# A change to a kernel

A Trainium2 kernel in raw Bass. Each change is traced through the code before it is run; then its result is given, and at the end why.

## The inputs

From the reference program:

~~~python
D_MODEL = 1024
BATCH = 1
SEQ = 256
DEPTH = 1
GRID_W = 64
CTX_LEN = 256
HEAD_DIM = 64
N_Q_HEADS = 8
N_KV_HEADS = 2
Q_GROUP = N_Q_HEADS // N_KV_HEADS
ATT_Q_W = N_Q_HEADS * HEAD_DIM
ATT_KV_W = N_KV_HEADS * HEAD_DIM
Q_BLOCK = 128
ROPE_THETA = 10000.0
ROPE_AXIS_DIM = HEAD_DIM // 2
HY_W = D_MODEL // 4
HY_ORDER = 2
HY_SHORT = 3
HY_BANDS = 16
HY_EMB = 2 * HY_BANDS + 1
HY_FFN = 64
HY_DECAY_TARGET = 1e-2
HY_DECAY_SHORT_PCT = 0.3
HY_DECAY_LONG_PCT = 1.5
FN_GROUPS = 4
FN_GROUP_W = D_MODEL // 16
FN_W = FN_GROUPS * FN_GROUP_W
MIX_W = ATT_Q_W + HY_W + FN_W
N_BRANCH = 3
OFF_Q = 0
OFF_K = OFF_Q + ATT_Q_W
OFF_V = OFF_K + ATT_KV_W
OFF_HY = OFF_V + ATT_KV_W
OFF_FN = OFF_HY + (HY_ORDER + 1) * HY_W
OFF_GATE = OFF_FN + FN_W
IN_W = OFF_GATE + N_BRANCH * D_MODEL
N_EXPERTS = 16
EXPERT_FF = 2 * D_MODEL
CAPACITY_FACTOR = 2
EPS = 1e-6
DEPTH_2 = 2
PLE_DIM = 256
D_MIX = D_MODEL
MLA_HEADS = 8
MLA_NOPE = 64
MLA_ROPE = 32
MLA_V = 64
Q_LORA = 256
KV_LORA = 128
def setup_inputs(seed=0):
    out = dict(first_inputs(seed))
    for name, value in second_inputs(seed + 1).items():
        if name != "x":
            out[name + "_2"] = value
    return out
def setup_inputs(seed=0):
    import zlib
    import numpy as np
    out = dict(_drawn_inputs(seed))
    spreads = {}
    factors = {'norm1_g': 5.089,
     'norm2_g': 5.782,
     'q_gain': 8.0,
     'k_gain': 8.0,
     'hy_short_b': 6.568,
     'hy_f_b1': 5.246,
     'hy_f_b2': 4.217,
     'hy_f_freq': 8.0,
     'q_norm_2': 7.341,
     'kv_norm_2': 3.752,
     'group_out_norm_2': 3.273}
    for name, (base, spread) in spreads.items():
        noise = np.random.default_rng([zlib.crc32(name.encode()), seed]).standard_normal(out[name].shape)
        drawn = base * np.exp(spread * noise) if base else spread * noise
        out[name] = jnp.asarray(drawn.astype(out[name].dtype))
    for name, factor in factors.items():
        out[name] = (out[name] * factor).astype(out[name].dtype)
    return out
~~~

## The kernel

This version passes the check below. Parts that the changes do not touch are left out, as marked.

~~~python
import math
from contextlib import ExitStack
import numpy as np
import concourse.bass as bass
from concourse import mybir
EPS = 1e-6
TAU = 2.0 * math.pi
C1 = 6.28125
C2 = float(np.float32(round((TAU - C1) * 2.0**21) / 2.0**21))
C3 = float(np.float32(TAU - C1 - C2))
MAGIC = 12582912.0
SLOTS = 6
class Queue:
    def __init__(self, engine, sem, chained):
        self.engine, self.sem, self.chained, self.n, self.seen = engine, sem, chained, 0, {}
    def wait(self, *marks):
        for mark in marks:
# ... lines 18 to 20 left out
    def do(self, fn, *marks, mark=True):
        self.wait(*marks)
        if self.chained:
            self.wait((self.sem, self.n))
        instruction = fn(self.engine)
# ... lines 26 to 30 left out
def program(nc, D, out):
# ... lines 32 to 37 left out
    with ctx:
        scope = [ctx]
        def sb(name, shape, dt=f32):
            return scope[-1].enter_context(nc.sbuf_tensor(name, shape, dt))
# ... lines 42 to 44 left out
        dve = Queue(nc.vector, sem("s_dve"), True)
        act = Queue(nc.scalar, sem("s_act"), True)
        pool = Queue(nc.gpsimd, sem("s_pool"), True)
        s_out = sem("s_out")
        PS = ctx.enter_context(nc.psum_tensor("PS", [128, 8, 512], f32))
        ring = sb("ring", [128, SLOTS, 2048])
        XN = sb("XN", [128, 2, 1024])
        T1 = sb("T1", [128, 1024])
        T2 = sb("T2", [128, 1024])
        SS = sb("SS", [128, 2, 512])
        stat = sb("stat", [128, 96])
# ... lines 56 to 62 left out
        def const(name, t=None):
            d = D[name]
            if t is None:
                t = sb("c_" + name, list(d.shape), d.dtype)
            s = sem("l_" + name)
# ... lines 68 to 100 stand in the diff
            def __init__(self, src, shape):
                self.n = len(items)
                self.src = src
                self.free = None
# ... lines 105 to 107 left out
                self.dst = flat if len(shape) == 1 else flat.rearrange("p (a b) -> p a b", a=shape[0])
                self.ap = self.dst
                self.mark = (s_ring[slot], 16 * (self.n // SLOTS + 1))
                items.append(self)
        def item(name, i, shape=None):
            src = D[name][i]
            return Item(src, list(src.shape[1:]) if shape is None else shape)
        XT = sb("XT", [128, 8, 256])
# ... lines 116 to 126 stand in the diff
        AT = sb("AT", [128, 2, 512])
        def V(fn, *w):
            return dve.do(fn, *w)
        def A(fn, *w):
            return act.do(fn, *w)
        def G(fn, *w):
            return pool.do(fn, *w)
        def mm(o, l, r, start, stop, *w, mark=False, skip=False):
            return pe.do(lambda e: e.matmul(o, l, r, start=start, stop=stop, skip_group_check=skip),
                         *w, mark=mark)
        def tr(o, i, *w, mark=False):
            n = i.shape[0]
            return pe.do(lambda e: e.transpose(o, i, ident[0:n, 0:n]), *w, mark=mark)
        free = [[] for _ in range(8)]
        def take(b):
            pe.wait(*free[b])
            free[b] = []
        def copy(q, o, i, *w):
            if q is act:
                return A(lambda e: e.activation(o, i, ACT.Copy), *w)
            return V(lambda e: e.tensor_copy(o, i), *w)
# ... lines 148 to 156 left out
        def rstd(col, n, width, after, scale=1.0):
# ... lines 158 to 166 left out
        def normalise(src, *w, o=None):
            o = XN if o is None else o
            for m in range(2):
                a = A(lambda e, m=m: e.activation(T1[:, :], src[:, m, :], ACT.Square,
                                                  accum_out=stat[:, m:m + 1]), *w)
            r = rstd(0, 2, 1024, a)
            v = V(lambda e: e.tensor_scalar(o[:, 0, :], src[:, 0, :], stat[:, 0:1], None, ALU.mult), *w)
            a = A(lambda e: e.activation(o[:, 1, :], src[:, 1, :], ACT.Copy, scale=stat[:, 1:2]), r)
            return v, a
        def turned(src, dst, n, banks, marks, sc=None, sh=None, extra=()):
            done = []
            for k0 in range(0, n, 2):
                b = banks[(k0 // 2) % len(banks)]
                take(b)
                ks = range(k0, min(k0 + 2, n))
                for k in ks:
                    for m in range(2):
                        t = tr(PS[:, b, (k % 2) * 256 + m * 128:(k % 2) * 256 + m * 128 + 128],
                               src[:, m, k * 128:k * 128 + 128], l_id, *marks, mark=(k == ks[-1] and m == 1))
                for k in ks:
                    o, i = dst[:, k, :], PS[:, b, (k % 2) * 256:(k % 2) * 256 + 256]
                    q = (dve, act)[(k0 // 2) % 2]
                    if sc is None:
                        d = copy(q, o, i, t, *extra)
                    else:
                        d = affine(q, o, i, sc(k), None if sh is None else sh(k), t, *extra)
                    free[b].append(d)
                done.append(d)
# ... lines 195 to 260 stand in the diff
            take(b)
            for m in range(2):
                for k in range(8):
                    kv_last = mm(PS[:, b, m * 256:m * 256 + 256], src[:, k, m * 128:m * 128 + 128],
                                 it.ap[:, k, :], k == 0, k == 7, it.mark, *mk, mark=(k == 7))
        it.free = kv_last
        take(6)
        take(7)
        wq = [item("wq", 0), item("wq", 1)]
        for m in range(2):
            for k in range(8):
                w = wq[k // 4]
# ... lines 273 to 278 stand in the diff
                                                  src(m), ACT.Square), *w)
                a = V(lambda e, m=m: e.tensor_reduce(stat[:, col + m * nh:col + m * nh + nh],
                                                     T1[:, 0:nh * hd].rearrange("p (h d) -> p h d", h=nh), X, ALU.add), a)
                act.wait(a)
            r = rstd(col, 2 * nh, hd, a, scale)
            for m in range(2):
                V(lambda e, m=m: e.tensor_tensor(
                    o(m), src(m), stat[:, col + m * nh:col + m * nh + nh].unsqueeze(2).to_broadcast([128, nh, hd]),
                    ALU.mult), *w)
                r = V(lambda e, m=m: e.tensor_tensor(
                    o(m), o(m), gain.unsqueeze(1).to_broadcast([128, nh, hd]), ALU.mult), l_small)
            return r
        def rope(o, m, nh, cos2, sin2, first, second, tmp):
            c = cos2.unsqueeze(1)
            s = sin2.unsqueeze(1)
            hd = cos2.shape[-1]
            t = tmp[:, 0:nh * hd].rearrange("p (h d) -> p h d", h=nh)
            V(lambda e: e.tensor_tensor(first(t), second(o), first(s).to_broadcast([128, nh, hd // 2]), ALU.mult))
# ... lines 297 to 302 stand in the diff
        kv_ps = PS[:, 4:6, :].rearrange("p a (m c) -> p (a m) c", m=2)
        vv = VV[:, :, 0:128]
        d_v = V(lambda e: e.tensor_copy(vv, kv_ps[:, :, 128:256]), kv_last)
        k_ps = lambda t: kv_ps[:, t, 0:128].rearrange("p (h d) -> p h d", h=2)
        head_norm(lambda m: k_ps(m), lambda m: kn[:, m], 2, 64, 0, small[:, 64:128], 1.0, kv_last, d_v)
        d_k = head_norm(lambda m: k_ps(2 + m), lambda m: kn[:, 2 + m], 2, 64, 0, small[:, 64:128], 1.0, kv_last)
        dve.wait(l_ropeA)
        for m in range(2):
            d_k = rope(kn[:, m], m, 2, ropeA[:, m, 0, :], ropeA[:, m, 1, :], even, odd, T2)
# ... lines 312 to 314 left out
        d_q = head_norm(q_ps, lambda m: QK[:, m, :, 0:64], 8, 64, 0, small[:, 0:64], 0.125, q_last)
        free[6] += [d_q]
        free[7] += [d_q]
        for m in range(2):
            d_q = rope(QK[:, m, :, 0:64], m, 8, ropeA[:, m, 0, :], ropeA[:, m, 1, :], even, odd, T2)
        def heads_T(src, dst, nh, hd, mark_in, banks=(0, 1)):
            done = []
            for h2 in range(0, nh, 2):
                b = banks[(h2 // 2) % 2]
                take(b)
                for i in range(2):
                    for m in range(2):
                        t = tr(PS[0:hd, b, i * 256 + m * 128:i * 256 + m * 128 + 128], src(m, h2 + i),
                               l_id, mark_in, mark=(i == 1 and m == 1))
                d = copy((dve, act)[(h2 // 2) % 2], dst[0:hd, h2:h2 + 2, :].rearrange("p a b -> p (a b)"),
                         PS[0:hd, b, :], t)
# ... lines 331 to 336 stand in the diff
        take(1)
        for g in range(2):
            for t4 in range(4):
                t = tr(PS[0:64, g, t4 * 128:t4 * 128 + 128], kn[:, t4, g, :], l_id, d_k, mark=(t4 == 3))
            d = copy((dve, act)[g], kt1[:, g, :], PS[0:64, g, :], t)
            free[g].append(d)
# ... lines 343 to 349 stand in the diff
            st = [dict() for _ in range(n)]
            def scores(g):
                hs, m, w = groups[g]
                b = g % 2
                take(b)
                for i, h in enumerate(hs):
                    t = mm(PS[:, b, i * w:i * w + w], q_of(h, m), k_of(h, w), True, True,
                           *ready, mark=(i == len(hs) - 1))
                src = PS[:, b, :]
                nh = len(hs)
                mask = mask_of(m, w)
                if mask is not None:
                    src = SS[:, b, :]
# ... lines 363 to 378 left out
            def turn(g):
# ... lines 380 to 385 left out
                d = copy((dve, act)[b], PT[:, b, :], PS[:, 2 + b, :], t, st[g - 2].get("p") if g > 1 else None)
                free[2 + b].append(d)
                st[g]["c"] = d
            def values(g):
                hs, m, w = groups[g]
                b = g % 2
                for i, h in enumerate(hs):
                    for kt in range(w // 128):
                        t = mm(PS[:, 4 + m, h * 64:h * 64 + 64],
                               PT[:, b, i * w + kt * 128:i * w + kt * 128 + 128], v_of(h, kt),
                               kt == 0, kt == w // 128 - 1, st[g]["c"], mark=True)
                st[g]["p"] = t
# ... lines 398 to 403 stand in the diff
            last = st[n - 1]["p"]
            V(lambda e: e.reciprocal(den[:, :, :], den[:, :, :]), st[n - 1]["e"])
            for m in range(2):
                d = V(lambda e, m=m: e.tensor_tensor(
                    AT[:, m, :].rearrange("p (h d) -> p h d", h=8),
                    PS[:, 4 + m, :].rearrange("p (h d) -> p h d", h=8),
                    den[:, m, :].unsqueeze(2).to_broadcast([128, 8, 64]), ALU.mult), last)
                free[4 + m].append(d)
            return d
        d = attend([([h], m, 512) for h in range(8) for m in range(2)],
# ... lines 414 to 518 stand in the diff
                for k in range(2):
# ... lines 520 to 525 stand in the diff
            ya, yb = v3(PT[:, 0, :]), v3(PT[:, 1, :])
            t1, t2 = v3(SS[:, 0, :]), v3(SS[:, 1, :])
            V(lambda e: e.tensor_tensor(ya, zs[0], hs[0], ALU.mult), t)
            V(lambda e: e.tensor_tensor(t1, zs[1], hs[1], ALU.mult))
            da = V(lambda e: e.tensor_tensor(ya, ya, t1, ALU.subtract))
            V(lambda e: e.tensor_tensor(yb, zs[0], hs[1], ALU.mult))
            V(lambda e: e.tensor_tensor(t2, zs[1], hs[0], ALU.mult))
            db = V(lambda e: e.tensor_tensor(yb, yb, t2, ALU.add))
            free[0].append(db)
            free[1].append(db)
            take(2)
            for m in range(2):
                for i, y in enumerate((ya, yb)):
# ... lines 539 to 544 stand in the diff
                                                 ALU.add), t)
                d = V(lambda e, m=m: e.tensor_tensor(o(m), SS[:, 0, 0:256], gate(m), ALU.mult))
            free[2].append(d)
            return d
        z2 = T1[:, 0:512].rearrange("p (m c) -> p m c", m=2)
        d = long_conv(lambda m: U[:, m, 0:256], lambda m: z2[:, m, :], lambda m: U[:, m, 256:512], 0, *m_u, d_h)
        hyo = AT[:, :, 0:256]
# ... lines 552 to 567 stand in the diff
            take(b)
            for m in range(2):
                t = mm(PS[:, b, :], fx[:, m, c * 128:c * 128 + 128], dft[:, 2 + m, :, :].rearrange("p a b -> p (a b)"),
# ... lines 571 to 595 stand in the diff
            ms = []
            for j, (src, k0, nk) in enumerate(srcs):
                b = 4 + (3 * n + j) % 4
                take(b)
                for i in range(2):
                    for k in range(nk):
                        t = mm(PS[:, b, i * 256:i * 256 + 256], it.ap[:, k0 + k, i * 128:i * 128 + 128],
                               src[:, k, :], k == 0, k == nk - 1, it.mark, *m_att, *m_hy, d_fn, mark=True)
                ms.append((b, t))
            it.free = t
# ... lines 606 to 619 stand in the diff
                b = 4 + 2 * n + m
                take(b)
                for k in range(8):
# ... lines 623 to 636 stand in the diff
        sh2 = lambda k: modT[:, 24 + k, 0:1]
        m_xn = normalise(XR, d_x)
        m_xT = turned(XN, XT, 8, (0, 1, 2, 3), m_xn, sc2, sh2, (m_aff2,))
        take(4)
        for m in range(2):
            for k in range(8):
                t = mm(PS[:, 4, m * 16:m * 16 + 16], XT[:, k, m * 128:m * 128 + 128], wr[:, k, :], k == 0, k == 7,
                       *m_xT, l_wr, mark=(k == 7))
# ... lines 645 to 648 left out
        d = V(lambda e: e.tensor_tensor(aff[:, :, :], lg, r1[:, 0:2].unsqueeze(2).to_broadcast([128, 2, 16]),
                                        ALU.subtract))
# ... lines 651 to 716 left out
        for ex in range(16):
# ... lines 718 to 751 left out
            for c in range(4):
                its = [item("md", (ex * 4 + c) * 2 + p) for p in range(2)]
                for n in range(2):
                    for j in range(4):
                        t = mm(PS[32 * j:32 * j + 32, n, :], PT[:, 0, c * 128 + 32 * j:c * 128 + 32 * j + 32],
                               its[j // 2].ap[:, j % 2, n * 512:n * 512 + 512], c == 0, c == 3,
                               its[j // 2].mark, d, mark=(j == 3), skip=True)
                its[0].free = its[1].free = t
            y = [copy(dve, T1[:, 0:512], PS[:, 0, :], t, prev.get("scatter")),
                 copy(act, T1[:, 512:1024], PS[:, 1, :], t)]
            free[0].append(y[0])
            free[1].append(y[1])
            for m in range(2):
                for n in range(2):
                    t = mm(PS[:, 4 + 2 * m + n, :], PW[:, 0, m * 128:m * 128 + 128], T1[:, n * 512:n * 512 + 512],
                           ex == 0, ex == 15, *y, pw, mark=True, skip=True)
# ... lines 768 to 774 stand in the diff
        m_xn = normalise(XR, d_x, o=XR)
        row = item("rows", 0)
        for m in range(2):
            d_x = V(lambda e, m=m: e.tensor_tensor(XR[:, m, :], XR[:, m, :], row.ap, ALU.mult), row.mark, *m_xn)
        row.free = d_x
        scope.pop().close()
# ... lines 781 to 841 left out
        def add_normed(b0, gain_row, scale, last):
# ... lines 843 to 846 left out
            row = item("rows", gain_row)
# ... lines 848 to 855 left out
        def ffn(lf, gcol, gain_row):
# ... lines 857 to 865 left out
            hm, dn, ready = {}, {}, {}
# ... lines 867 to 914 left out
        def wide_rows(name, l, rd):
            for b in (4, 5, 6, 7):
                take(b)
            for j in range(4):
                c, kh = j // 2, j % 2
# ... lines 920 to 939 left out
        for l in range(2):
# ... lines 941 to 944 left out
            XT2 = sb(f"XT2_{l}", [128, 8, 256])
            KT = XT2
            QT = sb(f"QT_{l}", [128, 8, 256])
            mix = sb(f"mix_{l}", [128, 8, 256])
            VV = sb(f"VV_{l}", [128, 4, 512])
            AT = sb(f"AT_{l}", [128, 2, 512])
            PP = sb(f"PP_{l}", [128, 4, 512])
            PB, PT = PP[:, 0:2, :], PP[:, 2:4, :]
            QK = sb(f"QK_{l}", [128, 2, 8, 96])
# ... lines 954 to 977 left out
            DQ = mix[:, 0:4, :].rearrange("p a b -> p (a b)").rearrange("p (m h d) -> p m h d", m=2, h=8)
            DK = mix[:, 4:8, :].rearrange("p a b -> p (a b)").rearrange("p (m h d) -> p m h d", m=2, h=8)
# ... lines 980 to 1006 left out
            m_qt = heads_T(lambda m, h: QK[:, m, h, :], QT, 8, 96, d_mq, (0, 1))
            it = item("wkvu", l)
            KK = PP[:, :, :].rearrange("p a b -> p (a b)")[:, 0:1536].rearrange("p (m h d) -> p m h d", m=2, h=8)
            for m in range(2):
                for c in range(2):
# ... lines 1012 to 1015 left out
                    src = PS[:, b, :].rearrange("p (h d) -> p h d", h=4)
# ... lines 1017 to 1023 left out
            m_kt = heads_T(lambda m, h: KK[:, m, h, :], KT, 8, 96, d_kk, (2, 3))
            groups = [([0, 1, 2, 3], 0, 128), ([4, 5, 6, 7], 0, 128)] + [([h, h + 1], 1, 256) for h in (0, 2, 4, 6)]
# ... lines 1026 to 1039 left out
            m_qt = heads_T(lambda m, h: DQ[:, m, h, :], QT, 8, 64, d_dqk, (0, 1))
            m_kt = heads_T(lambda m, h: DK[:, m, h, :], KT, 8, 64, d_dqk, (2, 3))
# ... lines 1042 to 1074 left out
            row = item("rows", 4 + 4 * l)
            for m in range(2):
                V(lambda e, m=m: e.scalar_tensor_tensor(T2[:, :], XN[:, m, :], stat[:, m:m + 1], row.ap,
                                                        ALU.mult, ALU.mult), row.mark)
                d_x = V(lambda e, m=m: e.tensor_tensor(XR[:, m, :], XR[:, m, :], T2[:, :], ALU.add))
            row.free = d_x
        sync = Queue(nc.sync, None, False)
        for it in items:
# ... lines 1083 to 1087 left out
            nc.sync.dma_start(it.dst, it.src).then_inc(it.mark[0], 16)
        sync.wait(d_x)
        nc.sync.dma_start(out[0].rearrange("(m p) d -> p m d", p=128), XR[:, :, :]).then_inc(s_out, 16)
        sync.wait((s_out, 16))
def constants():
# ... lines 1093 to 1095 left out
    sel2 = np.zeros((128, 2), f)
    selb = np.zeros((128, 128), f)
# ... lines 1098 to 1102 left out
    row = np.repeat(np.arange(n // 64), 64).astype(np.float64)
# ... lines 1104 to 1111 left out
    pos = np.arange(n, dtype=np.float64)
# ... lines 1113 to 1132 left out
    cd = np.zeros((128, 3, 128))
    for g in range(2):
        s = slice(64 * g, 64 * g + 64)
        cd[s, 0, s] = np.cos(tc) / 128.0
        cd[s, 1, s] = -np.sin(tc) / 128.0
# ... lines 1138 to 1150 left out
def blocks(w, kg, nb):
    K, N = w.shape
    a = w.reshape(K // 128 // kg, kg, 128, N // nb, nb)
    return np.ascontiguousarray(a.transpose(3, 0, 2, 1, 4).reshape(-1, 128, kg, nb))
def cols(v):
    v = v.reshape(-1, 128)
    return np.ascontiguousarray(v.T)
def layout(I):
    d = dict(constants())
    c2 = np.zeros((128, 8, 32), np.float32)
    c2[:, :, 0] = I["c"][0].reshape(8, 128).T
    c2[:, :, 1] = I["c_ctx"].reshape(8, 128).T
    d["c2T"] = c2
    tok = lambda a: np.ascontiguousarray(a.reshape(2, 128, -1).transpose(1, 0, 2))
    d["ctx_t"], d["x_t"] = tok(I["ctx"][0]), tok(I["x"][0])
    d["wmod"] = blocks(I["w_mod"][0], 4, 512)
# ... lines 1167 to 1173 stand in the diff
    w = I["w_in"][0]
    d["wkv"] = blocks(w[:, 512:768], 8, 256)
    d["wq"] = blocks(w[:, 0:512], 4, 512)
    d["why"] = blocks(w[:, 768:1536], 8, 256)
    d["wfn"] = blocks(w[:, 1536:1792], 8, 256)
    d["wgt"] = blocks(w[:, 1792:4864], 8, 256)
    d["wbr"] = blocks(I["w_branch"][0], 8, 256)
    d["wout"] = blocks(I["w_out"][0], 4, 512)
    d["fw1"] = np.ascontiguousarray(I["hy_f_w1"][0])
    d["fw2"] = np.concatenate([I["hy_f_w2"][0], I["hy_f_w3"][0]], axis=1)
    d["fvec"] = np.stack([I["hy_f_b1"][0], I["hy_f_b2"][0], I["hy_f_freq"][0]], axis=1)
    sw = np.concatenate([I["hy_short_w"][0], I["hy_short_b"]], axis=0)
    d["swT"] = np.ascontiguousarray(sw.reshape(4, 6, 128).transpose(2, 1, 0))
# ... lines 1187 to 1217 left out
def kernel(**inputs):
# ... lines 1219 to 1223 left out
    D = {k: nc.dram_tensor(f"in_{k}", a.shape, _mybir.dt.from_np(a.dtype), kind="ExternalInput").ap()
# ... lines 1225 to 1229 left out
~~~

## The check

Each version is built for the chip and then run in the instruction-level simulator with its race detector on. The run must end, and the outputs must be finite and agree with the reference within bounds. A version can fail by a data race, a semaphore race, a deadlock, NaN or inf, wrong values, a read of memory that it has not written, or a refusal by the build. The simulator fills memory that was never written with NaN and refuses most reads of bytes that still belong to an earlier tile.

## Change 1, to the kernel above

~~~diff
--- before.py
+++ after.py
@@ -68,33 +68,39 @@
             nc.scalar.dma_start(t[tuple(slice(None) for _ in d.shape)], d).then_inc(s, 16)
             return t, (s, 16)
         ident, l_id = const("ident")
-        small, l_small = const("small")
-        posi, l_pos = const("pos")
-        invs, l_inv = const("invs")
-        gT, l_gT = const("gT")
-        XR, l_x = const("x_t")
+        small = sb("c_small", [128, 128])
+        posi = sb("c_pos", [128, 2], mybir.dt.int32)
+        invs = sb("c_invs", [128, 48])
+        gT = sb("c_gT", [128, 86])
+        XR = sb("XR", [128, 2, 1024])
         first = ctx.enter_context(ExitStack())
         scope.append(first)
+        feats, l_feats = const("feats")
+        fw1, l_fw1 = const("fw1")
+        fvec, l_fvec = const("fvec")
+        fw2, l_fw2 = const("fw2")
         c2T, l_c2T = const("c2T")
+        sel2, l_sel2 = const("sel2")
+        bmodT, l_bm = const("bmodT")
+        decay, l_decay = const("decay")
+        cd, l_cd = const("cd")
+        dft, l_dft = const("dft")
         mix = sb("mix", [128, 8, 256])
         ctx_t, l_ctx = const("ctx_t", mix[:, :, :].rearrange("p (m a) b -> p m (a b)", m=2))
-        sel2, l_sel2 = const("sel2")
+        l_x = const("x_t", XR)[1]
         selb, l_selb = const("selb")
-        bmodT, l_bm = const("bmodT")
         n1T, l_n1 = const("n1T")
         ropeA, l_ropeA = const("ropeA")
-        feats, l_feats = const("feats")
-        fw1, l_fw1 = const("fw1")
-        fw2, l_fw2 = const("fw2")
-        fvec, l_fvec = const("fvec")
-        decay, l_decay = const("decay")
         swT, l_sw = const("swT")
-        dft, l_dft = const("dft")
         dftT, l_dftT = const("dftT")
-        cd, l_cd = const("cd")
         hyb, l_hyb = const("hyb")
         wr, l_wr = const("wr")
         iota, l_iota = const("iota")
+        small, l_small = const("small", small)
+        posi, l_pos = const("pos", posi)
+        invs, l_inv = const("invs", invs)
+        gT, l_gT = const("gT", gT)
+        HRI = sb("HRI", [128, 2, 2, 512])
         s_ring = [sem(f"s_ring{i}") for i in range(SLOTS)]
         items = []
         class Item:
@@ -116,11 +122,11 @@
         XT2 = sb("XT2", [128, 8, 256])
         modT = sb("modT", [128, 48, 2])
         affA = sb("affA", [128, 8, 4])
-        gB = sb("gB", [128, 1024])
+        gB = sb("gB", [128, 2, 1024])
         big = sb("big", [128, 24 * 256])
         PB = sb("PB", [128, 2, 512])
         PT = sb("PT", [128, 2, 512])
-        QK = big[:, 1536:3072].rearrange("p (m h d) -> p m h d", m=2, h=8)
+        QK = mix[:, 0:6, :].rearrange("p a b -> p (a b)").rearrange("p (m h d) -> p m h d", m=2, h=8)
         QT = sb("QT", [128, 8, 256])
         KT = XT2
         VV = sb("VV", [128, 4, 128])
@@ -195,66 +201,125 @@
             return done[-2:]
         c2s = sb("c2s", [128, 8, 32])
         m_c2 = A(lambda e: e.activation(c2s[:, :, :], c2T[:, :, :], ACT.Silu), l_c2T)
-        ev = PT
         ev_free = [None, None]
         ev_n = 0
-        def mod_rows(n, b):
+        queue = []
+        def fill(n):
+            while n > 0 and queue:
+                if next(queue[0], None) is None:
+                    queue.pop(0)
+                else:
+                    n -= 1
+        def drain():
+            while queue:
+                fill(1)
+        d_mod = {}
+        def mod_work(n, ev, gate=None):
+            nonlocal ev_n
+            b, tb = 6, 7
             take(b)
             for kh in range(2):
                 it = item("wmod", 2 * n + kh)
                 for j in range(4):
-                    last = mm(PS[32 * j:32 * j + 32, b, :], c2s[:, kh * 4 + j, :], it.ap[:, j, :],
-                              kh == 0, kh == 1, m_c2, it.mark, mark=(j == 3), skip=True)
-                it.free = last
-            return last
-        def mod_ev(n, b):
-            nonlocal ev_n
-            last = mod_rows(n, b)
+                    t = mm(PS[32 * j:32 * j + 32, b, :], c2s[:, kh * 4 + j, :], it.ap[:, j, :],
+                           kh == 0, kh == 1, m_c2, it.mark, mark=(j == 3), skip=True)
+                it.free = t
+            yield 1
             i = ev_n % 2
             ev_n += 1
-            d = copy((dve, act)[i], ev[:, i, :], PS[:, b, :], last, ev_free[i])
+            d = copy((dve, act)[i], ev[:, i, :], PS[:, b, :], t, ev_free[i])
             free[b].append(d)
-            return i, d
-        def mod_cols(n, b, tb):
-            i, d = mod_ev(n, b)
+            yield 1
             take(tb)
-            for q in range(4):
-                t = mm(PS[:, tb, 2 * q:2 * q + 2], ev[:, i, q * 128:q * 128 + 128], sel2[:, :],
-                       True, True, d, l_sel2, mark=(q == 3))
+            if gate is None:
+                for q in range(4):
+                    t = mm(PS[:, tb, 2 * q:2 * q + 2], ev[:, i, q * 128:q * 128 + 128], sel2[:, :],
+                           True, True, d, l_sel2, mark=(q == 3))
+                rows = bmodT[:, 4 * n:4 * n + 4].unsqueeze(2).to_broadcast([128, 4, 2])
+                o, x, w = modT[:, 4 * n:4 * n + 4, :], PS[:, tb, 0:8].rearrange("p (a b) -> p a b", b=2), l_bm
+            else:
+                t = mm(PS[:, tb, :], selb[:, :], ev[:, i, :], True, True, d, l_selb, mark=True)
+                bias = item("bmodg", gate * 2 + n % 2)
+                rows, w = bias.ap, bias.mark
+                o, x = gB[:, gate, (n % 2) * 512:(n % 2) * 512 + 512], PS[:, tb, :]
             ev_free[i] = t
-            o = modT[:, 4 * n:4 * n + 4, :]
-            bb = bmodT[:, 4 * n:4 * n + 4].unsqueeze(2).to_broadcast([128, 4, 2])
-            d = V(lambda e: e.tensor_tensor(o, PS[:, tb, 0:8].rearrange("p (a b) -> p a b", b=2), bb, ALU.add),
-                  t, l_bm)
-            free[tb].append(d)
-            return d
-        def mod_bcast(n, b, tb, which):
-            half = n % 2
-            i, d = mod_ev(n, b)
-            take(tb)
-            t = mm(PS[:, tb, :], selb[:, :], ev[:, i, :], True, True, d, l_selb, mark=True)
-            ev_free[i] = t
-            rows = None
-            if half == 0:
-                rows = item("bmodg", which)
-                mod_bcast.rows = rows
-            rows = mod_bcast.rows
-            o = gB[:, half * 512:half * 512 + 512]
-            d = V(lambda e: e.tensor_tensor(o, PS[:, tb, :], rows.ap[:, half * 512:half * 512 + 512], ALU.add),
-                  t, rows.mark)
-            if half == 1:
-                rows.free = d
-            free[tb].append(d)
-            return d
+            yield 1
+            d_mod[n] = V(lambda e: e.tensor_tensor(o, x, rows, ALU.add), t, w)
+            if gate is not None:
+                bias.free = d_mod[n]
+            free[tb].append(d_mod[n])
+        m_ctx = normalise(ctx_t, l_ctx, o=ctx_t)
+        m_xn = normalise(XR, l_x, *m_ctx)
         for n in range(4):
-            m_mod = mod_cols(n, n % 2, 2 + n % 2)
-        V(lambda e: e.tensor_scalar(affA[:, :, 0:2], modT[:, 8:16, :], 1.0, None, ALU.add), m_mod)
+            queue.append(mod_work(n, AT))
+        def sine(o, tmp, rows, cols, *w):
+            a, k = o[0:rows, 0:cols], tmp[0:rows, 0:cols]
+            V(lambda e: e.tensor_scalar(k, a, 1.0 / TAU, MAGIC, ALU.mult, ALU.add), *w)
+            V(lambda e: e.tensor_scalar(k, k, -MAGIC, None, ALU.add))
+            for c in (C1, C2, C3):
+                V(lambda e, c=c: e.scalar_tensor_tensor(a, k, -c, a, ALU.mult, ALU.add))
+            return V(lambda e: e.tensor_scalar(a, a, 3.1415925, -3.1415925, ALU.min, ALU.max))
+        take(4)
+        t = mm(PS[0:64, 4, 0:256], fw1[:, :], feats[:, :], True, True, l_fw1, l_feats, mark=True)
+        V(lambda e: e.tensor_scalar(T1[0:64, 0:256], PS[0:64, 4, 0:256], fvec[:, 0:1], fvec[:, 2:3],
+                                    ALU.add, ALU.mult), t, l_fvec)
+        d = sine(T1, T2, 64, 256)
+        fill(2)
+        a = A(lambda e: e.activation(T1[0:64, 0:256], T1[0:64, 0:256], ACT.Sin), d)
+        t = mm(PS[0:64, 4, 256:512], fw2[:, 0:64], T1[0:64, 0:256], True, True, a, l_fw2, mark=True)
+        V(lambda e: e.tensor_scalar(T1[0:64, 0:256], PS[0:64, 4, 256:512], fvec[:, 1:2], fvec[:, 2:3],
+                                    ALU.add, ALU.mult), t)
+        d = sine(T1, T2, 64, 256)
+        free[4].append(d)
+        fill(2)
+        a = A(lambda e: e.activation(T1[0:64, 0:256], T1[0:64, 0:256], ACT.Sin), d)
+        FF = XT2[:, :, :].rearrange("p a b -> p (a b)").rearrange("p (m s c) -> p m s c", m=2, s=2)
+        for m in range(2):
+            for s in range(2):
+                fill(1)
+                b = 2 * m + s
+                take(b)
+                t = mm(PS[:, b, :], T1[0:64, m * 128:m * 128 + 128], fw2[:, 64 + s * 512:64 + s * 512 + 512],
+                       True, True, a, mark=True)
+                d = V(lambda e, m=m, s=s, b=b: e.tensor_tensor(
+                    FF[:, m, s, :].rearrange("p (o c) -> p o c", o=2),
+                    PS[:, b, :].rearrange("p (o c) -> p o c", o=2),
+                    decay[:, m, s, :].unsqueeze(1).to_broadcast([128, 2, 256]), ALU.mult), t, l_decay)
+                free[b].append(d)
+        take(5)
+        t_abs = [None, None]
+        for m in range(2):
+            for s in range(2):
+                i = (2 * m + s) % 2
+                a = A(lambda e, m=m, s=s, i=i: e.activation(PB[:, i, :], FF[:, m, s, :], ACT.Abs), d, t_abs[i])
+                t = mm(PS[:, 5, :], cd[:, 2, :], PB[:, i, :], m == 0 and s == 0, m == 1 and s == 1,
+                       a, l_cd, mark=True)
+                t_abs[i] = t
+        fill(1)
+        rn = T2[:, 0:512]
+        d_rn = V(lambda e: e.reciprocal(rn, PS[:, 5, :]), t)
+        free[5].append(d_rn)
+        for m in range(2):
+            V(lambda e, m=m: e.tensor_tensor(PT[:, m, :], FF[:, m, 0, :], FF[:, m, 1, :], ALU.add))
+            d = V(lambda e, m=m: e.tensor_tensor(SS[:, m, :], FF[:, m, 0, :], FF[:, m, 1, :], ALU.subtract))
+        HR = HRI[:, 0, :, :]
+        HI = HRI[:, 1, :, :]
+        for i, (src, dst) in enumerate(((PT, HR), (SS, HI))):
+            for k in range(2):
+                b = 2 * i + k
+                take(b)
+                for m in range(2):
+                    t = mm(PS[:, b, :], dft[:, i, m, k * 128:k * 128 + 128], src[:, m, :], m == 0, m == 1,
+                           d, l_dft, mark=True)
+                fill(1)
+                d_h = V(lambda e, k=k, b=b, dst=dst: e.tensor_tensor(dst[:, k, :], PS[:, b, :], rn, ALU.mult), t)
+                free[b].append(d_h)
+        drain()
+        V(lambda e: e.tensor_scalar(affA[:, :, 0:2], modT[:, 8:16, :], 1.0, None, ALU.add), d_mod[3])
         m_affA = V(lambda e: e.tensor_tensor(affA[:, :, 0:2], affA[:, :, 0:2],
                                              n1T[:, 0:8].unsqueeze(2).to_broadcast([128, 8, 2]), ALU.mult), l_n1)
-        marks = normalise(ctx_t, l_ctx)
-        m_cT = turned(XN, XT2, 8, (0, 1), marks, lambda k: affA[:, k, 1:2], lambda k: modT[:, k, 1:2], (m_affA,))
-        marks = normalise(XR, l_x, *m_cT)
-        m_xT = turned(XN, XT, 8, (2, 3), marks, lambda k: affA[:, k, 0:1], lambda k: modT[:, k, 0:1], (m_affA,))
+        m_cT = turned(ctx_t, XT2, 8, (0, 1, 2, 3), m_ctx, lambda k: affA[:, k, 1:2], lambda k: modT[:, k, 1:2], (m_affA,))
+        m_xT = turned(XN, XT, 8, (0, 1, 2, 3), m_xn, lambda k: affA[:, k, 0:1], lambda k: modT[:, k, 0:1], (m_affA,))
         it = item("wkv", 0)
         for half, src, mk in ((0, XT, m_xT), (1, XT2, m_cT)):
             b = 4 + half
@@ -273,6 +338,76 @@
                 q_last = mm(PS[:, 6 + m, :], XT[:, k, m * 128:m * 128 + 128], w.ap[:, k % 4, :],
                             k == 0, k == 7, w.mark, *m_xT, mark=(k == 7))
         wq[0].free = wq[1].free = q_last
+        d_gate = []
+        def gate_work(n):
+            it = item("wgt", n)
+            b = 6 + n % 2
+            take(b)
+            for i in range(2):
+                for k in range(8):
+                    t = mm(PS[:, b, i * 256:i * 256 + 256], it.ap[:, k, i * 128:i * 128 + 128], XT[:, k, :],
+                           k == 0, k == 7, it.mark, *m_xT, mark=(k == 7))
+                    if k == 3 or (k == 7 and i == 0):
+                        yield 1
+            it.free = t
+            yield 1
+            d = copy((dve, act)[n % 2], big[:, n * 512:n * 512 + 512], PS[:, b, :], t)
+            free[b].append(d)
+            d_gate.append(d)
+        HP = XN[:, 0, 0:516].rearrange("p (a b) -> p a b", a=2)
+        HS = XN[:, 1, :].rearrange("p (i a b) -> p i a b", i=2, a=2)
+        U = mix[:, 0:6, :].rearrange("p a b -> p (a b)").rearrange("p (m c) -> p m c", m=2)
+        fx = mix[:, 6:8, :]
+        m_u = []
+        t_u = [None, None]
+        def hy_work(n):
+            it = item("why", n)
+            b = 6 + n % 2
+            take(b)
+            for i in range(2):
+                for k in range(8):
+                    t = mm(PS[:, b, i * 256:i * 256 + 256], it.ap[:, k, i * 128:i * 128 + 128], XT[:, k, :],
+                           k == 0, k == 7, it.mark, mark=(k == 7))
+                    if k == 3 or (k == 7 and i == 0):
+                        yield 1
+            it.free = t
+            yield 1
+            d = copy(dve, HP[:, :, 1:257], PS[:, b, :].rearrange("p (a b) -> p a b", a=2), t, g0)
+            free[b].append(d)
+            for i in range(2):
+                c = 2 * n + i
+                o = HS[:, n % 2, i, :]
+                V(lambda e: e.tensor_scalar(o, HP[:, i, 0:256], swT[:, c, 0:1], swT[:, c, 3:4], ALU.mult, ALU.add),
+                  l_sw, t_u[n % 2])
+                for j in (1, 2):
+                    d = V(lambda e: e.scalar_tensor_tensor(o, HP[:, i, j:j + 256], swT[:, c, j:j + 1], o,
+                                                           ALU.mult, ALU.add))
+            yield 1
+            take(b)
+            for i in range(2):
+                for m in range(2):
+                    t = tr(PS[:, b, m * 256 + i * 128:m * 256 + i * 128 + 128], HS[:, n % 2, i, m * 128:m * 128 + 128],
+                           d, mark=(i == 1 and m == 1))
+            t_u[n % 2] = t
+            yield 1
+            d = copy(act, U[:, :, n * 256:n * 256 + 256], PS[:, b, :].rearrange("p (m c) -> p m c", m=2), t)
+            free[b].append(d)
+            m_u.append(d)
+        d_fx = []
+        def fn_work():
+            it = item("wfn", 0)
+            take(7)
+            for m in range(2):
+                for k in range(8):
+                    t = mm(PS[:, 7, m * 256:m * 256 + 256], XT[:, k, m * 128:m * 128 + 128], it.ap[:, k, :],
+                           k == 0, k == 7, it.mark, mark=(k == 7))
+                    if k == 3 or (k == 7 and m == 0):
+                        yield 1
+            it.free = t
+            yield 1
+            d = copy(act, fx, PS[:, 7, :].rearrange("p (a b) -> p a b", a=2), t)
+            free[7].append(d)
+            d_fx.append(d)
         def head_norm(src, o, nh, hd, col, gain, scale, *w):
             for m in range(2):
                 a = A(lambda e, m=m: e.activation(T1[:, 0:nh * hd].rearrange("p (h d) -> p h d", h=nh),
@@ -297,6 +432,8 @@
             V(lambda e: e.tensor_tensor(second(t), first(o), second(s).to_broadcast([128, nh, hd // 2]), ALU.mult))
             V(lambda e: e.tensor_tensor(o, o, c.to_broadcast([128, nh, hd]), ALU.mult))
             return V(lambda e: e.tensor_tensor(o, o, t, ALU.add))
+        for n in range(2):
+            queue.append(gate_work(n))
         even = lambda a: a[:, :, 0::2]
         odd = lambda a: a[:, :, 1::2]
         kn = SS[:, 0, :].rearrange("p (t h d) -> p t h d", t=4, h=2)
@@ -331,6 +468,7 @@
                 free[b].append(d)
                 done.append(d)
             return done[-2:]
+        drain()
         marks = []
         kt1 = KT[0:64, 0:4, :].rearrange("p (g a) b -> p g (a b)", g=2)
         take(0)
@@ -343,7 +481,18 @@
             marks.append(d)
         m_kt = marks
         m_qt = heads_T(lambda m, h: QK[:, m, h, 0:64], QT, 8, 64, d_q, (2, 3))
-        def attend(groups, q_of, k_of, v_of, mask_of, ready):
+        g0 = G(lambda e: e.memset(HP[:, :, 0:1], 0.0), *m_xT)
+        g0 = G(lambda e: e.memset(HP[:, :, 257:258], 0.0))
+        queue.append(hy_work(0))
+        queue.append(hy_work(1))
+        queue.append(hy_work(2))
+        queue.append(fn_work())
+        ev2 = XT2[:, 4:8, :].rearrange("p (i a) b -> p i (a b)", i=2)
+        for n in range(2, 12):
+            queue.append(gate_work(n))
+            if n < 10:
+                queue.append(mod_work(n + 2, ev2, {4: 0, 5: 0, 10: 1, 11: 1}.get(n + 2)))
+        def attend(groups, q_of, k_of, v_of, mask_of, ready, steps=0):
             take(4)
             take(5)
             n = len(groups)
@@ -398,6 +547,7 @@
             for g in range(n + 1):
                 if g < n:
                     scores(g)
+                fill(steps)
                 if g:
                     turn(g - 1)
                     values(g - 1)
@@ -414,105 +564,9 @@
                    lambda h, m: QT[0:64, h, m * 128:m * 128 + 128],
                    lambda h, w: kt1[:, h // 4, :],
                    lambda h, kt: VV[:, kt, (h // 4) * 64:(h // 4) * 64 + 64],
-                   lambda m, w: None, m_kt + m_qt + [d_v])
+                   lambda m, w: None, m_kt + m_qt + [d_v], 2)
         attT = QT[:, 0:4, :]
         m_att = turned(AT, attT, 4, (0, 1), [d])
-        HP = big[:, 0:6 * 258].rearrange("p (a b) -> p a b", a=6)
-        HS = big[:, 6 * 258:6 * 258 + 6 * 256].rearrange("p (a b) -> p a b", a=6)
-        U = mix[:, 0:6, :].rearrange("p a b -> p (a b)").rearrange("p (m c) -> p m c", m=2)
-        g0 = G(lambda e: e.memset(HP[:, :, 0:1], 0.0), d)
-        g0 = G(lambda e: e.memset(HP[:, :, 257:258], 0.0))
-        for n in range(3):
-            it = item("why", n)
-            b = 2 + n % 2
-            take(b)
-            for i in range(2):
-                for k in range(8):
-                    t = mm(PS[:, b, i * 256:i * 256 + 256], it.ap[:, k, i * 128:i * 128 + 128], XT[:, k, :],
-                           k == 0, k == 7, it.mark, mark=(k == 7))
-            it.free = t
-            d = copy((dve, act)[n % 2], HP[:, 2 * n:2 * n + 2, 1:257],
-                     PS[:, b, :].rearrange("p (a b) -> p a b", a=2), t)
-            free[b].append(d)
-            for i in range(2):
-                c = 2 * n + i
-                V(lambda e, c=c: e.tensor_scalar(HS[:, c, :], HP[:, c, 0:256], swT[:, c, 0:1], swT[:, c, 3:4],
-                                                 ALU.mult, ALU.add), d, g0, l_sw)
-                for j in (1, 2):
-                    d_hs = V(lambda e, c=c, j=j: e.scalar_tensor_tensor(
-                        HS[:, c, :], HP[:, c, j:j + 256], swT[:, c, j:j + 1], HS[:, c, :], ALU.mult, ALU.add))
-        for c in range(6):
-            b = 6 + (c // 2) % 2
-            if c % 2 == 0:
-                take(b)
-            for m in range(2):
-                t = tr(PS[:, b, m * 256 + (c % 2) * 128:m * 256 + (c % 2) * 128 + 128],
-                       HS[:, c, m * 128:m * 128 + 128], d_hs, mark=True)
-            if c % 2:
-                d_u = copy((dve, act)[(c // 2) % 2], U[:, :, (c - 1) * 128:(c + 1) * 128],
-                           PS[:, b, :].rearrange("p (m c) -> p m c", m=2), t)
-                free[b].append(d_u)
-                if c == 1:
-                    m_u = [d_u]
-                else:
-                    m_u.append(d_u)
-        def sine(o, tmp, rows, cols, *w):
-            a, k = o[0:rows, 0:cols], tmp[0:rows, 0:cols]
-            V(lambda e: e.tensor_scalar(k, a, 1.0 / TAU, MAGIC, ALU.mult, ALU.add), *w)
-            V(lambda e: e.tensor_scalar(k, k, -MAGIC, None, ALU.add))
-            for c in (C1, C2, C3):
-                V(lambda e, c=c: e.scalar_tensor_tensor(a, k, -c, a, ALU.mult, ALU.add))
-            return V(lambda e: e.tensor_scalar(a, a, 3.1415925, -3.1415925, ALU.min, ALU.max))
-        take(4)
-        t = mm(PS[0:64, 4, 0:256], fw1[:, :], feats[:, :], True, True, l_fw1, l_feats, mark=True)
-        V(lambda e: e.tensor_scalar(T1[0:64, 0:256], PS[0:64, 4, 0:256], fvec[:, 0:1], fvec[:, 2:3],
-                                    ALU.add, ALU.mult), t, l_fvec)
-        d = sine(T1, T2, 64, 256)
-        a = A(lambda e: e.activation(T1[0:64, 0:256], T1[0:64, 0:256], ACT.Sin), d)
-        t = mm(PS[0:64, 4, 256:512], fw2[:, 0:64], T1[0:64, 0:256], True, True, a, l_fw2, mark=True)
-        V(lambda e: e.tensor_scalar(T1[0:64, 0:256], PS[0:64, 4, 256:512], fvec[:, 1:2], fvec[:, 2:3],
-                                    ALU.add, ALU.mult), t)
-        d = sine(T1, T2, 64, 256)
-        free[4].append(d)
-        a = A(lambda e: e.activation(T1[0:64, 0:256], T1[0:64, 0:256], ACT.Sin), d)
-        FF = XT2[:, :, :].rearrange("p a b -> p (a b)").rearrange("p (m s c) -> p m s c", m=2, s=2)
-        for m in range(2):
-            for s in range(2):
-                b = 2 * m + s
-                take(b)
-                t = mm(PS[:, b, :], T1[0:64, m * 128:m * 128 + 128], fw2[:, 64 + s * 512:64 + s * 512 + 512],
-                       True, True, a, mark=True)
-                d = V(lambda e, m=m, s=s, b=b: e.tensor_tensor(
-                    FF[:, m, s, :].rearrange("p (o c) -> p o c", o=2),
-                    PS[:, b, :].rearrange("p (o c) -> p o c", o=2),
-                    decay[:, m, s, :].unsqueeze(1).to_broadcast([128, 2, 256]), ALU.mult), t, l_decay)
-                free[b].append(d)
-        take(5)
-        t_abs = [None, None]
-        for m in range(2):
-            for s in range(2):
-                i = (2 * m + s) % 2
-                a = A(lambda e, m=m, s=s, i=i: e.activation(PB[:, i, :], FF[:, m, s, :], ACT.Abs), d, t_abs[i])
-                t = mm(PS[:, 5, :], cd[:, 2, :], PB[:, i, :], m == 0 and s == 0, m == 1 and s == 1,
-                       a, l_cd, mark=True)
-                t_abs[i] = t
-        rn = T2[:, 0:512]
-        d_rn = V(lambda e: e.reciprocal(rn, PS[:, 5, :]), t)
-        free[5].append(d_rn)
-        for m in range(2):
-            V(lambda e, m=m: e.tensor_tensor(PT[:, m, :], FF[:, m, 0, :], FF[:, m, 1, :], ALU.add))
-            d = V(lambda e, m=m: e.tensor_tensor(SS[:, m, :], FF[:, m, 0, :], FF[:, m, 1, :], ALU.subtract))
-        HR = XN[:, 0, :].rearrange("p (k c) -> p k c", k=2)
-        HI = XN[:, 1, :].rearrange("p (k c) -> p k c", k=2)
-        for i, (src, dst) in enumerate(((PT, HR), (SS, HI))):
-            for k in range(2):
-                b = 2 * i + k
-                take(b)
-                for m in range(2):
-                    t = mm(PS[:, b, :], dft[:, i, m, k * 128:k * 128 + 128], src[:, m, :], m == 0, m == 1,
-                           d, l_dft, mark=True)
-                d_h = V(lambda e, k=k, b=b, dst=dst: e.tensor_tensor(dst[:, k, :], PS[:, b, :], rn, ALU.mult), t)
-                free[b].append(d_h)
         def long_conv(z, o, gate, order, *w):
             for i in range(2):
                 take(i)
@@ -520,6 +574,7 @@
                     for m in range(2):
                         t = mm(PS[:, i, k * 256:k * 256 + 256], dft[:, i, m, k * 128:k * 128 + 128], z(m),
                                m == 0, m == 1, *w, mark=True)
+            fill(4)
             zs = [PS[:, i, :].rearrange("p (k c) -> p k c", k=2) for i in range(2)]
             hs = [h[:, :, order * 256:order * 256 + 256] for h in (HR, HI)]
             v3 = lambda a: a.rearrange("p (k c) -> p k c", k=2)
@@ -539,6 +594,7 @@
                     for k in range(2):
                         t = mm(PS[:, 2, m * 256:m * 256 + 256], dftT[:, i, k, m * 128:m * 128 + 128], y[:, k, :],
                                i == 0 and k == 0, i == 1 and k == 1, db, l_dftT, mark=True)
+            fill(2)
             for m in range(2):
                 V(lambda e, m=m: e.tensor_tensor(SS[:, 0, 0:256], z(m), hyb[:, order, :], ALU.mult), l_hyb)
                 V(lambda e, m=m: e.tensor_tensor(SS[:, 0, 0:256], SS[:, 0, 0:256], PS[:, 2, m * 256:m * 256 + 256],
@@ -552,16 +608,7 @@
         d = long_conv(lambda m: z2[:, m, :], lambda m: hyo[:, m, :], lambda m: U[:, m, 512:768], 1, d)
         hyT = QT[:, 4:6, :]
         m_hy = turned(hyo, hyT, 2, (0, 1), [d])
-        it = item("wfn", 0)
-        take(3)
-        for m in range(2):
-            for k in range(8):
-                t = mm(PS[:, 3, m * 256:m * 256 + 256], XT[:, k, m * 128:m * 128 + 128], it.ap[:, k, :],
-                       k == 0, k == 7, it.mark, mark=(k == 7))
-        it.free = t
-        fx = PB[:, 0, :].rearrange("p (m c) -> p m c", m=2)
-        d = copy(act, PB[:, 0, :], PS[:, 3, :], t)
-        free[3].append(d)
+        d = d_fx[0]
         f1 = PT
         for c in range(2):
             b = 4 + c
@@ -571,25 +618,15 @@
                        m == 0, m == 1, d, mark=True)
             dd = copy((dve, act)[c], f1[:, c, :], PS[:, b, :], t)
             free[b].append(dd)
-            take(6)
+            if c == 0:
+                take(3)
             for i in range(2):
-                t = mm(PS[:, 6, c * 256:c * 256 + 256], cd[:, i, :], f1[:, c, i * 256:i * 256 + 256],
+                t = mm(PS[:, 3, c * 256:c * 256 + 256], cd[:, i, :], f1[:, c, i * 256:i * 256 + 256],
                        i == 0, i == 1, dd, mark=True)
         fnT = QT[:, 6:8, :]
-        d_fn = V(lambda e: e.tensor_copy(fnT.rearrange("p a b -> p (a b)"), PS[:, 6, :]), t)
-        free[6].append(d_fn)
-        GT = big[:, :].rearrange("p (a b) -> p a b", a=24)
-        for n in range(12):
-            it = item("wgt", n)
-            b = n % 4
-            take(b)
-            for i in range(2):
-                for k in range(8):
-                    t = mm(PS[:, b, i * 256:i * 256 + 256], it.ap[:, k, i * 128:i * 128 + 128], XT[:, k, :],
-                           k == 0, k == 7, it.mark, mark=(k == 7))
-            it.free = t
-            d_g = A(lambda e, n=n, b=b: e.activation(big[:, n * 512:n * 512 + 512], PS[:, b, :], ACT.Sigmoid), t)
-            free[b].append(d_g)
+        d_fn = V(lambda e: e.tensor_copy(fnT.rearrange("p a b -> p (a b)"), PS[:, 3, :]), t)
+        free[3].append(d_fn)
+        drain()
         for n in range(4):
             it = item("wbr", n)
             srcs = ((attT, 0, 4), (hyT, 4, 2), (fnT, 6, 2))
@@ -606,14 +643,13 @@
             o = mix[:, 2 * n:2 * n + 2, :].rearrange("p a b -> p (a b)")
             g = lambda j: big[:, (8 * j + 2 * n) * 256:(8 * j + 2 * n) * 256 + 512]
             for j, (b, t) in enumerate(ms):
+                d_g = A(lambda e: e.activation(g(j), g(j), ACT.Sigmoid), d_gate[4 * j + n])
                 dst = o if j == 0 else T1[:, 0:512]
                 d = V(lambda e, j=j, b=b, dst=dst: e.tensor_tensor(dst, PS[:, b, :], g(j), ALU.mult), t, d_g)
                 free[b].append(d)
                 if j:
                     d = V(lambda e: e.tensor_tensor(o, o, T1[:, 0:512], ALU.add))
         m_mix = d
-        for n in (4, 5):
-            mod_bcast(n, n % 2, 2 + n % 2, 0)
         for n in range(2):
             w2 = [item("wout", 2 * n), item("wout", 2 * n + 1)]
             for m in range(2):
@@ -623,14 +659,10 @@
                     t = mm(PS[:, b, :], mix[:, k, m * 128:m * 128 + 128], w2[k // 4].ap[:, k % 4, :],
                            k == 0, k == 7, w2[k // 4].mark, m_mix, mark=(k == 7))
                 c = slice(n * 512, n * 512 + 512)
-                V(lambda e, b=b, c=c: e.tensor_tensor(T1[:, 0:512], PS[:, b, :], gB[:, c], ALU.mult), t)
+                V(lambda e, b=b, c=c: e.tensor_tensor(T1[:, 0:512], PS[:, b, :], gB[:, 0, c], ALU.mult), t)
                 d_x = V(lambda e, m=m, c=c: e.tensor_tensor(XR[:, m, c], XR[:, m, c], T1[:, 0:512], ALU.add))
                 free[b].append(d_x)
             w2[0].free = w2[1].free = t
-        for n in (6, 7, 8, 9):
-            m_mod = mod_cols(n, n % 2, 2 + n % 2)
-        for n in (10, 11):
-            mod_bcast(n, n % 2, 2 + n % 2, 1)
         V(lambda e: e.tensor_scalar(affA[:, :, 2:3], modT[:, 32:40, 0:1], 1.0, None, ALU.add))
         m_aff2 = V(lambda e: e.tensor_tensor(affA[:, :, 2:3], affA[:, :, 2:3], n1T[:, 8:16].unsqueeze(2), ALU.mult))
         sc2 = lambda k: affA[:, k, 2:3]
@@ -768,7 +800,7 @@
             prev["scatter"] = t
         for m in range(2):
             src = PS[:, 4 + 2 * m:6 + 2 * m, :].rearrange("p a b -> p (a b)")
-            V(lambda e, src=src: e.tensor_tensor(T2[:, :], src, gB[:, :], ALU.mult), t)
+            V(lambda e, src=src: e.tensor_tensor(T2[:, :], src, gB[:, 1, :], ALU.mult), t)
             d_x = V(lambda e, m=m: e.tensor_tensor(XR[:, m, :], XR[:, m, :], T2[:, :], ALU.add))
             free[4 + 2 * m].append(d_x)
             free[5 + 2 * m].append(d_x)
@@ -1167,7 +1199,7 @@
     d["bmodT"] = cols(I["b_mod"][0])
     row = lambda a: np.ascontiguousarray(np.broadcast_to(a[:, None, :], (a.shape[0], 128, a.shape[1])))
     bm = I["b_mod"][0].reshape(6, 1024)
-    d["bmodg"] = row(np.stack([bm[2], bm[5]]))
+    d["bmodg"] = row(bm[[2, 5]].reshape(4, 512))
     d["n1T"] = np.concatenate([cols(I["norm1_g"][0]), cols(I["norm2_g"][0])], axis=1)
     d["small"] = np.ascontiguousarray(np.broadcast_to(
         np.concatenate([I["q_gain"][0], I["k_gain"][0]])[None, :], (128, 128)))
~~~

### Trace

1. The diff in order:
   - Constants: `small`, `posi`, `invs`, `gT` and `XR` are allocated first and loaded later, other loads are reordered, and `HRI` [128,2,2,512] is new.
   - Buffers: `gB` doubles, and `QK` moves from `big` to `mix[:, 0:6]`.
   - Modulation becomes the generator `mod_work` (banks 6, 7; ring items `wmod` and `bmodg`), run through `queue`, `fill` and `drain`.
   - `ctx_t` is normalised in place. The filter block moves to the front, using banks 0 to 5.
   - `gate_work`, `hy_work` and `fn_work` use banks 6 and 7. `HP` and `HS` sit in `XN`, and `U` and `fx` in `mix`.
   - A drain is added before `kt1`. Ten gates, three hy, one fn and eight mod jobs are queued, and `attend` gains `steps=2`.
   - The old hy, filter, wfn and wgt blocks go. `long_conv` gains fills, and the FN output moves to bank 3.
   - Sigmoid moves to the wbr loop, `gB` gets an index, and `bmodg` is repacked.

2. Load placement. The five early tensors are allocated before scope `first`, so they outlive it, and the later `const(name, t)` returns the same names. ACT waits `l_x` before the XR squares. `mybir.dt.int32` is a legal name. The host shapes of `gT`, `invs` and `pos` are in left-out lines, so their agreement cannot be checked.

3. Space. Growth is 8192 B for `HRI` and 4096 B for `gB`. The printed tensors, with constant sizes read off their use, add to about 199 KB: ring 49152, big 24576, ten or so of 8192, and smaller ones. The Trainium skill gives about 208 KiB usable (212992 B). Roughly 13 KB is left for unseen small tensors (`den`, `aff` and others). The total cannot be closed and stays a residual risk.

4. In-place `ctx_t`. Is a row overwritten before its square is taken? `rstd(0, 2, 1024, a)` waits on the last square, and the V write and ACT write follow it. The second `normalise` takes `*m_ctx`, so `stat[:, 0:2]` and T1 are not reused early. `turned(ctx_t, ..., m_ctx)` waits on both writers. Closed.

5. First four mod jobs. Each takes bank 6, copies to `AT[:, i]`, takes bank 7 and adds into `modT[:, 4n:4n+4]`. The third job reuses `AT[:, 0]` after `ev_free[0]`. `drain()` runs before `d_mod[3]` is read. `affA` needs modT 8 to 15, jobs 2 and 3, and the shifts need 0 to 7, jobs 0 and 1; all are DVE writes in its chained queue before `m_affA`. Closed.

6. Filter block with fills. Could a fill disturb T1, T2, PB or banks 0 to 5? Apart from its ring items, `mod_work` here writes only AT, modT and banks 6 and 7, and its `t`, `d`, `i` are generator locals, so the outer `t` survives. T1 held ACT squares, and DVE passed them in `rstd` before writing T1. The first T1 write also waits `t, l_fvec`. `fw1`, `feats`, `fw2`, `decay`, `cd` and `dft` each have a wait at first use. Closed.

7. XT2 reuse. FF lives in XT2, and then `m_cT` writes XT2. The ACT half waits `m_affA`, a DVE mark after the FF sum and difference. The DVE half comes after `d_rn`, which waited the PE mark that waited each Abs. Closed.

8. QK over `ctx_t` in `mix`. `head_norm` for Q waits `q_last`. The Trainium skill states that matmuls start and complete in program order, so the `ctx_t` transposes are done. Shape: 6*256 = 1536 = 2*8*96. `big` is then free for gates 0 and 1. These take banks 6 and 7 at the drain, after `free[6] += [d_q]` and `free[7] += [d_q]`. Closed.

9. HP and HS in XN. `g0` waits `*m_xT`, whose two marks cover DVE and ACT evacuations of all XN transposes, and the second memset is chained after the first. GpSimd writes SBUF, which is legal. `copy(dve, HP[:, :, 1:257], ..., t, g0)` leaves columns 0 and 257 zero. Job 1 overwrites HP only behind job 0's DVE readers. HS: job 2 uses slot 0 and waits `t_u[0]`, set by job 0's last transpose. Jobs run serially because `queue[0]` is finished before it is popped. Closed.

10. U over QK. Job 0's ACT copy into `mix` waits `t`, a PE transpose issued after the `m_qt` transposes of QK. `fx` in `mix[:, 6:8]` waits its own matmul, later than every `ctx_t` read. U blocks n = 0, 1, 2 fill columns 0 to 767, matching `gate` slices 256:512 and 512:768. Closed.

11. Are `m_u` and `d_fx[0]` filled in time? `hy_work` yields three times in its matmuls and three times after, so 6; three jobs give 18. `fn_work` yields 4 times. That is 22. `attend` has 16 groups, 17 trips, `fill(2)` each, so 34. Finished jobs are popped without being counted. Both lists are ready before `long_conv`. Closed.

12. Banks during attention. Attention uses 0 to 5, and queued work 6 and 7 with `take` before each reuse. A gate group paused at k == 3 keeps its bank, and interleaved matmuls with start set go to other banks, so `has_written` there is untouched. `hy_work` takes b again before transposing over its evacuated data. Closed.

13. `ev2` = `XT2[:, 4:8]`. `kt1` holds chunks 0 to 3, so they are disjoint. Old context data was read by the wkv matmuls, older on PE than the `t` that the copy waits. `ev_n` is 4 on entry, so slots alternate 0, 1 with their marks. Closed.

14. Gate rows and indices. Jobs 4, 5, 10, 11 map to gate 0, 0, 1, 1 with halves 0, 1, 0, 1. `bmodg` index gate*2 + n%2 gives 0 to 3, matching `bm[[2, 5]].reshape(4, 512)`. n from 2 to 9 gives mod jobs 4 to 11 once each. `gB[:, 0, c]` and `gB[:, 1, :]` are read on DVE after the drain.

15. Ring deadlock. Does an item wait on a slot whose release is issued behind its consumer? Items are created only inside the head job or after drains, at most three open in one mod job against six slots. Each `free` is set before the job ends, `bias.free` included. Closed.

16. `long_conv` and FN. `fill(4)` and `fill(2)` touch `big`, `gB`, `modT`, `ev2` and banks 6 and 7, but not T1, SS, PT, AT or banks 0 to 2. HR and HI are in `HRI`, so XN reuse cannot spoil them. FN takes bank 3 once; the c = 1 start clears bits of a finished group, which leaves its data intact, and one DVE copy reads after the last `t`.

17. Sigmoid. `g(j)` starts at (8j+2n)*256 = (4j+n)*512. `d_gate[4*j + n]` is that gate's mark, since gates finish in order 0 to 11. Example j=2, n=3: index 11, columns 5632 to 6143. `drain()` precedes the loop, and the DVE multiply waits `d_g`. `affA` for norm 2 reads modT 32 to 39, jobs 8 and 9, on DVE behind their writes. Closed.

18. Weighing. No printed line gives a fault. The riskiest new access is `U` and `fx` landing in `mix` over QK and `ctx_t`, closed by the wait on the later PE mark `t`. What remains is unseen allocation and the early shapes. The forecast is that the version passes.

Verdict before the run: it passes the check (chance of passing: 84 in 100).

### Result

The version passed the check.

## Why change 1 passed

A near version failed with a data race:

~~~text
RaceCondition: Single-core race (core 0)
WRITE(stat) without proper synchronization with prior op READ(stat) which is DVE instruction #5, but this WRITE is only synchronized with DVE instructions through #4.
Prior Instruction I-97 : DVE TensorScalarPtr wait:S[s_dve]>=4 out=[dt.float32@mix_set:[[2048, 128], [1, 1024]]] in=[dt.float32@mix_set:[[2048, 128], [1, 1024]], dt.float32@stat_set:[[96, 128], [1, 1]]] op0=AluOpType.mult reverse0=False op1=AluOpType.bypass reverse1=False apply_transpose=False is_tensor_scalar_addr=False is_scalar_tensor_tensor=False is_tensor_tensor_scan=False negate_second_output=False  update:S[s_dve]++1
[cut]
~~~

From that version to this one:

~~~diff
--- before.py
+++ after.py
@@ -250,5 +250,5 @@
             free[tb].append(d_mod[n])
         m_ctx = normalise(ctx_t, l_ctx, o=ctx_t)
-        m_xn = normalise(XR, l_x)
+        m_xn = normalise(XR, l_x, *m_ctx)
         for n in range(4):
             queue.append(mod_work(n, AT))
~~~

The riskiest place is the call `m_xn = normalise(XR, l_x, *m_ctx)`, moved to the front. Both normalisations share `stat[:, 0:2]` and `T1`. For the context, DVE multiplies `src[:, 0, :]` by `stat[:, 0:1]`, while ACT scales row 1 after waiting only on `r`, the mark of `rstd`. ACT's next instruction, the first `ACT.Square` of `XR`, writes `stat[:, 0:1]` through `accum_out`. Nothing on ACT's own queue covers DVE's read. `m_ctx` carries that multiply's mark `v`, so the Square waits for it.

The near version drops `*m_ctx`. Its message names I-97, a DVE multiply from `mix` into `mix` with a one-column `stat` operand, which is `normalise(ctx_t, ...)` in place. It is DVE instruction #5, and the writer is ordered only through #4, which fits ACT having waited only on `r`. The writing instruction is cut from the message; likely it is the Square for m = 0.

The old kernel was protected by `marks = normalise(XR, l_x, *m_cT)`, because the `m_cT` marks come later than that read. The deciding rule, that a rewrite on another engine must wait for the last reader, comes from the message. The Trainium skill agrees that engines order only through semaphores.

On a chip. No chip run of this version is shown, and a pass in the simulator leaves that open.

The trace in hindsight. The forecast was right. Step 4 decided it: it says that `*m_ctx` keeps `stat[:, 0:2]` and T1 from early reuse, and the near run confirms this for `stat`. Step 18 ranked `U` and `fx` in `mix` as the riskiest access; that access holds too, by the PE mark.

Recounted: 6 + 6 + 6 + 4 = 22 yields against 17 × 2 = 34; 12288 B of growth; `bmodg` indices 0 to 3; gate 11 at columns 5632 to 6143.

Step 3's total and step 2's host shapes rested on left-out lines, and the pass settles both for the build and the simulator. Step 4 also leaned on the unprinted body of `rstd`; the message's #4 and #5 fit its reading.

To carry over. When back-to-back calls of a helper share a scratch column, check that the second call's first writer waits for the first call's last reader on every other engine, and not only for the mark that the writer's own engine last waited on.
